# A change to a kernel

A Trainium2 kernel in raw Bass. Each change is traced through the code before it is run; then its result is given, and at the end why.

## The inputs

From the reference program:

~~~python
D_MODEL = 1024
BATCH = 1
SEQ = 1024
DEPTH = 1
DEC_BATCH = 1
DEC_SEQ = 256
PAST_LEN = 128
GRID_W = 64
CHUNK = 128
A_GROUPS = 4
A_WIDTH = 512
A_GC = A_WIDTH // A_GROUPS
POOL_WINDOWS = (2, 4, 8, 16)
B_WIDTH = 512
B_GC = B_WIDTH // len(POOL_WINDOWS)
N_HEADS = 8
N_KV_HEADS = 2
HEAD_DIM = 64
C_WIDTH = N_HEADS * HEAD_DIM
KV_WIDTH = N_KV_HEADS * HEAD_DIM
Q_BLOCK = 128
ROPE_THETA = 10000.0
ROPE_PAIRS_AXIS = HEAD_DIM // 4
D_WIDTH = 512
CONV_W = 3
N_BRANCHES = 4
A_COLS = 2 * A_WIDTH
B_COLS = B_WIDTH
C_COLS = C_WIDTH + 2 * KV_WIDTH
D_COLS = 3 * D_WIDTH
G_COLS = N_BRANCHES * D_MODEL
OFF_A = 0
OFF_B = OFF_A + A_COLS
OFF_C = OFF_B + B_COLS
OFF_D = OFF_C + C_COLS
OFF_G = OFF_D + D_COLS
N_IN = OFF_G + G_COLS
N_EXPERTS = 16
D_FF_EXPERT = 1024
EC_CAPACITY = 2
ALPHA = (2 * DEPTH) ** 0.25
BETA = (8 * DEPTH) ** -0.25
LN_EPS = 1e-5
RMS_EPS = 1e-6
kernel_name = 'hybrid_bidir_encoder_two_groups'
_drawn_inputs = setup_inputs
def setup_inputs(seed: int = 0) -> dict:
    key = jax.random.key(seed)
    ks = iter(jax.random.split(key, 40))
    def nrm(shape, scale):
        return jax.random.normal(next(ks), shape, jnp.float32) * scale
    L, D, E, F = DEPTH, D_MODEL, N_EXPERTS, D_FF_EXPERT
    return {
        'x_prompt': nrm((BATCH, SEQ, D), 1.0),
        'x_sample': nrm((DEC_BATCH, DEC_SEQ, D), 1.0),
        'c_prompt': nrm((BATCH, D), 1.0),
        'c_sample': nrm((DEC_BATCH, D), 1.0),
        'w_ada': nrm((L, D, 6 * D), 0.5 * D ** -0.5),
        'b_ada': nrm((L, 6 * D), 0.02),
        'w_in': nrm((L, D, N_IN), D ** -0.5),
        'a_ln_g': 1.0 + nrm((L, A_WIDTH), 0.02),
        'a_ln_b': nrm((L, A_WIDTH), 0.02),
        'a_ws': nrm((L, A_GROUPS, CHUNK, CHUNK), CHUNK ** -0.5),
        'a_bs': 1.0 + nrm((L, A_GROUPS, CHUNK), 0.02),
        'b_wg': nrm((L, len(POOL_WINDOWS), B_GC, B_GC), B_GC ** -0.5),
        'b_scale': 1.0 + nrm((L, B_WIDTH), 0.02),
        'c_q_g': 1.0 + nrm((L, HEAD_DIM), 0.02),
        'c_k_g': 1.0 + nrm((L, HEAD_DIM), 0.02),
        'd_conv': nrm((L, CONV_W, D_WIDTH), CONV_W ** -0.5),
        'p_a': nrm((L, A_WIDTH, D), A_WIDTH ** -0.5),
        'p_b': nrm((L, B_WIDTH, D), B_WIDTH ** -0.5),
        'p_c': nrm((L, C_WIDTH, D), C_WIDTH ** -0.5),
        'p_d': nrm((L, D_WIDTH, D), D_WIDTH ** -0.5),
        'w_o': nrm((L, D, D), BETA * D ** -0.5),
        'ln1_g': 1.0 + nrm((L, D), 0.02),
        'ln1_b': nrm((L, D), 0.02),
        'r_w': nrm((L, D, E), D ** -0.5),
        'r_b': nrm((L, E), 0.01),
        'e_w1': nrm((L, E, D, F), D ** -0.5),
        'e_w3': nrm((L, E, D, F), D ** -0.5),
        'e_w2': nrm((L, E, F, D), BETA * F ** -0.5),
        'ln2_g': 1.0 + nrm((L, D), 0.02),
        'ln2_b': nrm((L, D), 0.02),
    }
def setup_inputs(seed=0):
    import zlib
    import numpy as np
    out = dict(_drawn_inputs(seed))
    spreads = {}
    factors = {'b_ada': 4.297,
     'a_ln_g': 64.0,
     'a_ln_b': 64.0,
     'a_bs': 60.763,
     'b_scale': 50.0,
     'c_q_g': 48.327,
     'c_k_g': 48.604,
     'ln1_g': 7.636,
     'ln1_b': 7.703,
     'r_b': 64.0,
     'ln2_g': 7.608,
     'ln2_b': 8.024,
     'r_w': 4.212,
     'e_w1': 4.263,
     'e_w3': 3.973,
     'e_w2': 3.961}
    for name, (base, spread) in spreads.items():
        noise = np.random.default_rng([zlib.crc32(name.encode()), seed]).standard_normal(out[name].shape)
        drawn = base * np.exp(spread * noise) if base else spread * noise
        out[name] = __import__('jax').numpy.asarray(drawn.astype(out[name].dtype))
    for name, factor in factors.items():
        out[name] = (out[name] * factor).astype(out[name].dtype)
    return out
~~~

## The kernel

This version passes the check below. Parts that the changes do not touch are left out, as marked.

~~~python
import itertools
from contextlib import ExitStack
import numpy as np
import concourse.bass as bass
from concourse import mybir
F32 = mybir.dt.float32
U32 = mybir.dt.uint32
ALU = mybir.AluOpType
ACT = mybir.ActivationFunctionType
AX = mybir.AxisListType
ds = bass.ds
P = 128
T_PROMPT, T_SAMPLE = 1024, 256
# ... lines 14 to 17 left out
D = 1024
KD = D // P
W_BR = 512
KB = W_BR // P
# ... lines 22 to 29 left out
NE = 16
CAP_P, CAP_S = 2 * T_PROMPT // NE, 2 * T_SAMPLE // NE
CAP = CAP_P + CAP_S
# ... lines 33 to 40 left out
class Chain:
    def __init__(self, eng, sem):
        self.eng, self.sem, self.n, self.base = eng, sem, 0, 0
    def did(self, instruction):
        instruction.then_inc(self.sem, 1)
        self.n += 1
    def settle(self):
        self.eng.wait_ge(self.sem, self.base + self.n)
    def enter(self, i, per_turn):
        self.before, self.per = self.n, per_turn
        self.base, self.n = self.before + i * per_turn, 0
# ... lines 52 to 54 left out
def build(nc, x, c, w_ada, b_ada, w_in, a_ln_g, a_ln_b, a_ws, a_bs, b_wg, b_scale, c_q_g, c_k_g,
          d_conv, p_all, w_o, ln1_g, ln1_b, r_w, r_b, e_w1, e_w3, e_w2, ln2_g, ln2_b,
          rope, inv_count, out):
    with ExitStack() as ctx:
        def sb(name, shape, dt=F32):
            return ctx.enter_context(nc.sbuf_tensor(name, shape, dt))
        def sem(name):
            return ctx.enter_context(nc.semaphore(name))
        def sems(names):
            return [sem(name) for name in names.split()]
# ... lines 65 to 85 left out
        RQ = sb("RQ", [P, 8960])
        RV = sb("RV", [P, 5120])
        RY = sb("RY", [P, 5120])
        RW = sb("RW", [P, 3072])
        RT = sb("RT", [P, 7040])
        RC = sb("RC", [P, 2048])
# ... lines 92 to 120 left out
        PS = ctx.enter_context(nc.psum_tensor("PS", [P, 8, 512], F32))
# ... lines 122 to 138 left out
        HT, KH = T // 2, KD // 2
# ... lines 140 to 148 left out
        s2, s3, s4 = (RT[:, 4288 + 512 * i:4800 + 512 * i].rearrange("p (k n) -> p k n", k=KH) for i in range(3))
# ... lines 150 to 168 left out
        sums, inverse = small[:, 32:36], small[:, 36:40]
# ... lines 170 to 193 left out
        PT, ST = T_PROMPT // P, T_SAMPLE // P
# ... lines 195 to 200 left out
        affT = RT[0:TK, 0:HALF]
# ... lines 202 to 204 left out
        lpart_ps, lpart_sb = PS[:, 6, 128:256], RT[:, 5120:5248]
# ... lines 206 to 208 left out
        top_v, top_f = RT[0:TK, 512:640], RT[0:TK, 640:768]
        top_i = sb("top_i", [TK, CAP_P], U32)
        top_ranks = RT[:, 768:960].rearrange("p (a n) -> p a n", a=2)
        first_wins, index_gap = RT[:, 960:960 + NE], RT[:, 976:976 + NE]
        idx_p, idx_s = sb("idx_p", [P, NE], U32), sb("idx_s", [CAP_S, NE], U32)
        gate_p, gate_s = sb("gate_p", [P, NE]), sb("gate_s", [P, NE])
        get_idx_p, get_idx_s = sb("get_idx_p", [P, 1], U32), sb("get_idx_s", [CAP_S, 1], U32)
        add_idx_p, add_idx_s = sb("add_idx_p", [P, 1], U32), sb("add_idx_s", [P, 1], U32)
        QW = D // 4
# ... lines 218 to 220 left out
        w_half = [RV[:, 0:4096].rearrange("p (k n) -> p k n", k=KD)]
        w_half += [R1[:, 4096 * c:4096 * c + 4096].rearrange("p (k n) -> p k n", k=KD) for c in (4, 3, 2, 1, 0)]
        xg_p, xg_s = RQ[:, 0:D], RQ[0:CAP_S, D:2 * D]
        xgT, gT = (RQ[:, 2048 + 1280 * i:3328 + 1280 * i].rearrange("p (k n) -> p k n", k=KD) for i in range(2))
        g2_p, g2_s = RQ[:, 4608:4608 + D], RQ[:, 5632:5632 + QW]
        out_p, out_s = RQ[:, 5888:6912], RQ[:, 6912:6912 + QW]
        silu = [RQ[:, 7168 + CAP * s:7168 + CAP * (s + 1)] for s in range(2)]
        xt_p = PS[:, 0:2, :].rearrange("p a (b n) -> p (a b) n", n=P)
        xt_s = PS[:, 2, 0:KD * CAP_S].rearrange("p (k n) -> p k n", k=KD)
# ... lines 230 to 235 stand in the diff
        ln2g_b, ln2b_b = row(RY, 0), row(RY, 1)
        y_in = [row(RT, 1 + i) for i in range(5)] + [row(RW, i) for i in range(3)] + [row(RC, i) for i in range(ST)]
        chosen_in, y_spent = row(RY, 2), [row(RY, 3), row(RY, 4)]
        Y_LOADS = ((0,), (1,), (2, 3), (4, 5), (6, 7), (8, 9))
        nth_last = lambda i: i if i < PT else i + 1
        mod2_by_feature, mod2_rows_turned = sems("mod2_by_feature mod2_rows_turned")
        mod2_rows_copied, mod2_rows_stored = sems("mod2_rows_copied mod2_rows_stored")
        row_constants_in, w_o_in, x1_scaled = sems("row_constants_in w_o_in x1_scaled")
        sample_rows_in, router_w_in = sems("sample_rows_in router_w_in")
        y_row_stored, h2_row_stored = [sem("y_row_stored0"), sem("y_row_stored1")], [sem("h2_row_stored0"), sem("h2_row_stored1")]
        merged_tile_taken, w_o_product_done, y_gated, x_added = sems("merged_tile_taken w_o_product_done y_gated x_added")
        var2_ready, rstd2_ready, x1_ready, h2_ready = sems("var2_ready rstd2_ready x1_ready h2_ready")
        h2_turned, h2T_copied, logits_done, logit_max_ready = sems("h2_turned h2T_copied logits_done logit_max_ready")
        route_exp_done, affinity_ready, affinity_turned = sems("route_exp_done affinity_ready affinity_turned")
# ... lines 250 to 262 stand in the diff
        y_tile_in, out_stored = [sem(f"y_tile_in{i}") for i in range(len(Y_LOADS))], sem("out_stored")
        y_landed = [(y_tile_in[n], 16 * len(group)) for n, group in enumerate(Y_LOADS) for i in group]
        last_gains_in = sem("last_gains_in")
        chosen_rows_stored, sample_stored = sems("chosen_rows_stored sample_stored")
        y_summed, y_mean_ready, y_squared, var3_ready = sems("y_summed y_mean_ready y_squared var3_ready")
        rstd3_ready, y_centred, last_ready = sems("rstd3_ready y_centred last_ready")
        h_kept_moved = sem("h_kept_moved")
        pair_weights_in, p_tiles_in = [sem("pair_weights_in0"), sem("pair_weights_in1")], sem("p_tiles_in")
        weight_sums_ready, token_sums_ready = sems("weight_sums_ready token_sums_ready")
        p_sums_ready, y_sums_ready = sems("p_sums_ready y_sums_ready")
        block_done, block_used, gate_ready, merge_added, conv_taken, conv_done = sems("block_done block_used gate_ready merge_added conv_taken conv_done")
        spatial_done, spatial_used, ya_ready = sems("spatial_done spatial_used ya_ready")
        pooled_by_pool, pooled_by_dve = sems("pooled_by_pool pooled_by_dve")
        branch_constants_in = sem("branch_constants_in")
        scores_done, score_max_ready, exp_done = sems("scores_done score_max_ready exp_done")
        inverse_ready, scaled_by_pool, scaled_by_act, prob_turned = sems("inverse_ready scaled_by_pool scaled_by_act prob_turned")
        probT_by_act, probT_by_dve, weighted_done, y_c_ready = sems("probT_by_act probT_by_dve weighted_done y_c_ready")
# ... lines 280 to 283 left out
        def gate_pairs(branch):
            return [Pair("gate", (COL_G + branch * D + 256 * i, COL_G + branch * D + 256 * i + P), 2 * i, branch, i) for i in range(4)]
# ... lines 286 to 301 left out
        def next_block(banks):
            bank = min(range(banks), key=lambda i: last_in_bank[i])
# ... lines 304 to 308 left out
        P_USE = ("p11", "p21", "p22", "p12")
# ... lines 310 to 341 left out
        setup_rows_in, silu_c_done, setup_rows_turned = sems("setup_rows_in silu_c_done setup_rows_turned")
        columns_ready = sem("columns_ready")
        w_ada_in = [sem(f"w_ada_in{m}") for m in range(4)]
        mod_ready_to_multiply, mod_parts_done = sems("mod_ready_to_multiply mod_parts_done")
        mod_parts_copied = sem("mod_parts_copied")
        mod_summed, mod_ready = sems("mod_summed mod_ready")
# ... lines 348 to 350 left out
        ws_in_sem, ws_turned = sems("ws_in_sem ws_turned")
        x_tile_in = [sem("x_tile_in0"), sem("x_tile_in1")]
        var_ready, rstd_ready, xh_ready, xh_turned = sems("var_ready rstd_ready xh_ready xh_turned")
        h_tile_ready, h_joined = sems("h_tile_ready h_joined")
        z1_done, z2_done, z3_done, z_copied, v_gelu_ready = sems("z1_done z2_done z3_done z_copied v_gelu_ready")
        qk_rotated, v_normed, v_ready, qk_turned, qk_copied = sems("qk_rotated v_normed v_ready qk_turned qk_copied")
        vector_own, pool_own = sems("vector_own pool_own")
        block = ctx.enter_context(nc.Block())
# ... lines 359 to 388 left out
        def _(sp):
# ... lines 390 to 460 left out
            sp.dma_start(wo_first, w_o[0:D - P, :].rearrange("(k p) n -> p k n", p=P)).then_inc(w_o_in, 16)
            sp.dma_start(wo_last, w_o[D - P:D, :]).then_inc(w_o_in, 16)
# ... lines 463 to 472 left out
            everywhere(sh2_b[1], mod_rows[1, D:2 * D]).then_inc(sample_rows_in, 16)
            everywhere(sc2_b[1], mod_rows[1, 2 * D:3 * D]).then_inc(sample_rows_in, 16)
# ... lines 475 to 481 left out
            def rows_turn(i, more, between=None):
                for s in range(2):
                    t = 2 * i + s
                    at = sp.snap(256 * i + P * s) if not isinstance(i, int) else 256 * i + P * s
                    if more:
                        sp.wait_ge(x_added, t + 1)
                        sp.dma_start(x_row[s], x[ds(at + 256, P), :]).then_inc(x_tile_in[s], 16)
                    sp.wait_ge(x1_scaled, t + 1)
                    sp.dma_start(y_rows[ds(at, P), :], xa_row[s]).then_inc(y_row_stored[s], 16)
# ... lines 491 to 494 left out
                    sp.dma_start(h2_rows[ds(at, P), :], h2_row[s]).then_inc(h2_row_stored[s], 16)
            HALVES = ((e_w1, 0), (e_w3, 0), (e_w1, 512), (e_w3, 512), (e_w2, 0), (e_w2, 512))
            def load_half(e, c):
                w, lo = HALVES[c]
                sp.dma_start(w_half[c], w[ds(e, 1), :, lo:lo + 512].rearrange("a (k p) n -> p (a k) n", p=P)) \
                  .then_inc(expert_half_in[c], 16)
# ... lines 501 to 520 left out
            for part in (1, 2):
                load_half(0, part)
# ... lines 523 to 531 left out
            for part in (3, 4, 5):
                load_half(0, part)
            everywhere(g2_p, mod_rows[0, 3 * D:4 * D]).then_inc(last_rows_in, 16)
            for j in range(4):
                sp.dma_start(g2_s[32 * j:32 * j + 32, :], mod_rows[1, 3 * D + QW * j:3 * D + QW * (j + 1)]
                             .rearrange("(a n) -> a n", a=1).to_broadcast([32, QW])).then_inc(last_rows_in, 16)
            for s in range(ST):
# ... lines 539 to 546 left out
            sp.wait_ge(sample_ab_done, 1)
            for part in range(4):
                load_half(1, part)
            sp.wait_ge(w2_product_done, 3)
# ... lines 551 to 558 stand in the diff
                sp.dma_start(y_in[t], y_rows[P * t:P * t + P, :]).then_inc(y_landed[t][0], 16)
            for t in range(PT):
                if t == PT - 2:
                    sp.wait_ge(out_s_added, 16 * NE)
                    for i in range(PT, TILES):
                        sp.dma_start(y_in[i], y_rows[P * i:P * i + P, :]).then_inc(y_landed[i][0], 16)
                sp.wait_ge(last_ready, t + 1)
                sp.dma_start(out[P * t:P * t + P, :], y_in[t]).then_inc(out_stored, 16)
            for t in range(PT, TILES):
                sp.wait_ge(last_ready, nth_last(t) + 1)
                sp.dma_start(out[P * t:P * t + P, :], y_in[t]).then_inc(sample_stored, 16)
            sp.wait_ge(out_stored, 16 * PT)
            sp.wait_ge(sample_stored, 16 * ST)
            sp.wait_ge(chosen_rows_stored, 16)
        @block.gpsimd
        def _(pool):
            own = Chain(pool, pool_own)
            columns = itertools.cycle(range(16))
            def carrier():
                at = next(columns)
                own.did(pool.tensor_tensor(carried[:, at:at + 1], half[:, 0:1], half[:, 1:2], ALU.add))
# ... lines 580 to 591 left out
            def turn(i, ahead, front=False):
                for s in range(2):
# ... lines 594 to 599 left out
                    pool.tensor_copy(hT[:, :, ds(i * 256 + s * P, P)], h_tile[s]).then_inc(h_joined, 1)
# ... lines 601 to 605 left out
                    v = vln[:, ds(t, 1), :].rearrange("p a n -> p (a n)")
# ... lines 607 to 634 left out
            for g, w in ((0, WINDOWS[0]), (2, WINDOWS[2])):
# ... lines 636 to 645 left out
                src, dst, a = sum_a, sum_b, 1
                while 2 * a < w:
                    own.settle()
                    own.did(pool.tensor_tensor(dst[:, 2 * a:n - 2 * a], src[:, a:n - 3 * a], src[:, 3 * a:n - a], ALU.add))
                    src, dst, a = dst, src, 2 * a
# ... lines 651 to 659 left out
                for at, lo, m in SEGS:
                    pool.tensor_tensor(y1[:, g, lo + 8:lo + m - 8], src[:, at + 8:at + m - 8], z_pad[:, at + 8:at + m - 8],
                                       ALU.subtract).then_inc(pooled_by_pool, 1)
# ... lines 663 to 666 left out
            def take(i, s):
                carrier()
                pool.tensor_copy(m_tile[s], merged[:, :, ds(256 * i + P * s, P)]).then_inc(merged_tile_taken, 1)
# ... lines 670 to 698 left out
            def gather_first(dst, rows, idx, kept, wait, count):
                indexed(0, ((idx[:, :], kept),), wait, count)
                pool.indirect_dma_start(out=dst, out_offset=None, in_=rows,
                                        in_offset=bass.IndirectOffsetOnAxis(ap=idx[:, 0:1], axis=0)).then_inc(rows_gathered, 16)
            def gather(e, wait, count):
                indexed(e, ((get_idx_p[:, :], idx_p), (get_idx_s[:, :], idx_s)), wait, count)
                for dst, idx in ((xg_p, get_idx_p), (xg_s, get_idx_s)):
                    pool.indirect_dma_start(out=dst, out_offset=None, in_=h2_rows,
                                            in_offset=bass.IndirectOffsetOnAxis(ap=idx[:, 0:1], axis=0)).then_inc(rows_gathered, 16)
            def scatter(e, first=False):
                for idx, kept, ready, added, src, dst in (
# ... lines 710 to 715 left out
                    pool.indirect_dma_start(out=dst, out_offset=bass.IndirectOffsetOnAxis(ap=idx[:, 0:1], axis=0),
                                            in_=src, in_offset=None, compute_op=ALU.add).then_inc(added, 16)
# ... lines 718 to 733 left out
            with pool.Fori(2, NE - 1) as e:
                own.enter(e - 2, per)
# ... lines 736 to 742 left out
            indexed(NE - 1, ((add_idx_p[:, :], idx_p),), out_p_added, 16 * (NE - 1))
            pool.indirect_dma_start(out=chosen_in, out_offset=None, in_=y_rows,
                                    in_offset=bass.IndirectOffsetOnAxis(ap=add_idx_p[:, 0:1], axis=0)).then_inc(rows_gathered, 16)
# ... lines 746 to 749 left out
            pool.indirect_dma_start(out=y_rows.rearrange("t (q n) -> (t q) n", n=QW), out_offset=bass.IndirectOffsetOnAxis(ap=add_idx_s[:, 0:1], axis=0),
                                    in_=out_s, in_offset=None, compute_op=ALU.add).then_inc(out_s_added, 16)
            last_power(PT - 1)
            power2(var3_ready, rstd3_ready, ln_cols(2, 1), PT + 1)
            pool.wait_ge(out_stored, 16 * PT)
            pool.wait_ge(last_ready, PT + 1)
            pool.indirect_dma_start(out=out, out_offset=bass.IndirectOffsetOnAxis(ap=add_idx_p[:, 0:1], axis=0),
                                    in_=out_p, in_offset=None).then_inc(chosen_rows_stored, 16)
            for i in range(PT, TILES):
                last_power(i)
        @block.scalar
        def _(act):
            act.wait_ge(setup_rows_in, 64)
            act.activation(rows_in[0:16, :], rows_in[0:16, :], ACT.Silu).then_inc(silu_c_done, 1)
            def keep_part1(m):
# ... lines 765 to 767 left out
                act.activation(part_sb[m % 2], part_ps[m % 2], ACT.Copy).then_inc(mod_parts_copied, 1)
# ... lines 769 to 774 left out
            def modulate(i, s, group):
                t = 2 * i + s
                act.wait_ge(xh_turned, t + 1)
                if not (isinstance(i, int) and i == 0):
# ... lines 779 to 781 left out
            def keep_qk(i, s, turned=tp):
                act.wait_ge(qk_turned, 2 * i + s + 1)
                act.activation(qT[:, :, ds(i * 256 + s * P, P)], turned[s][:, 0:4, :], ACT.Copy)
                act.activation(kT[:, :, ds(i * 256 + s * P, P)], turned[s][:, 4:6, :], ACT.Copy).then_inc(qk_copied, 1)
            def exp(st):
                v = st.n % 2
                for u in range(2):
# ... lines 789 to 791 left out
                    act.activation(st.prob(u), score_ps[u][:, 0:st.keys], ACT.Exp,
                                   bias=small[:, u:u + 1], scale=HD ** -0.5,
                                   accum_out=sums[:, 2 * v + u:2 * v + u + 1]).then_inc(exp_done, 1)
            def scale(st):
# ... lines 796 to 798 left out
                act.activation(p, p, ACT.Copy, scale=inverse[:, 2 * v + 1:2 * v + 2]).then_inc(scaled_by_act, 1)
            def turn(i, group):
                first = isinstance(i, int) and i == 0
                for s in range(2):
# ... lines 803 to 806 left out
                    act.activation(z_qkv[s][:, 0:512], z1, ACT.Copy).then_inc(z_copied, 1)
# ... lines 808 to 810 left out
                    act.activation(z_qkv[s][:, 512:768], z2, ACT.Copy).then_inc(z_copied, 1)
# ... lines 812 to 843 left out
            def copy_turned(st):
                for f, (u, b0, nb, bank) in enumerate(st.fills[:st.half]):
# ... lines 846 to 848 left out
                    act.activation(probT[st.n % 2][:, b0:b0 + nb, st.heads[u] // 4, :],
                                   PS[:, bank, 0:nb * P].rearrange("p (b n) -> p b n", n=P), ACT.Copy).then_inc(probT_by_act, 1)
            def keep_part(st):
# ... lines 852 to 859 left out
                act.activation(part2_sb, part2_ps[not st.prompt], ACT.Copy).then_inc(mod_parts_copied, 1)
# ... lines 861 to 869 left out
            def pair(pr):
                curve = {"gate": ACT.Sigmoid, "u": ACT.Gelu_apprx_tanh}.get(pr.kind)
                m, src, _ = pr.block["P1"]
# ... lines 873 to 880 left out
                act.activation(part_of(pr, c2), src, ACT.Copy).then_inc(block_used, 1)
                if not pr.n:
                    act.wait_ge(mod2_rows_turned, 1)
                    act.activation(rows_in[0:64, :], modr_ps, ACT.Copy).then_inc(mod2_rows_copied, 1)
# ... lines 885 to 890 left out
                if pr.both:
                    m, src, _ = pr.block["Q1"]
# ... lines 893 to 895 left out
                    act.activation(part_of(pr, d2), src, ACT.Copy).then_inc(block_used, 1)
                if pr.mixed:
                    for q, name in enumerate(MIX):
                        m, src, _ = pr.block[name]
                        act.wait_ge(block_done, m + 1)
                        act.wait_ge(block_used, m)
                        act.activation(quarter_of(y1, q // 2, q % 2), src, ACT.Copy, scale=colT[:, 76 + q // 2:77 + q // 2]).then_inc(block_used, 1)
            for pr in pairs:
                pair(pr)
            def route(part, t):
                s, sample = t % 2, t >= PT
                if part == "x1":
# ... lines 908 to 910 left out
                    act.activation(xa_row[s], (x1s_row if sample else x1_row)[s], ACT.Copy, scale=ALPHA).then_inc(x1_scaled, 1)
                elif part == "h":
# ... lines 913 to 915 left out
                    act.activation(h2sT if sample else h2T[s], h2ts_ps if sample else h2t_ps, ACT.Copy).then_inc(h2T_copied, 1)
                elif part == "part":
                    act.wait_ge(logit_parts_done, t + 1)
                    act.activation(lpart_sb, lparts_ps if sample else lpart_ps, ACT.Copy).then_inc(logit_parts_copied, 1)
                elif part == "aff":
                    act.wait_ge(affinity_turned, t + 1)
                    row, col = t * P // HALF * 32, t * P % HALF
                    act.activation(affT[row:row + NE, col:col + P], affT_ps[row:row + NE, :], ACT.Copy).then_inc(affinity_copied, 1)
# ... lines 924 to 928 left out
            act.activation(m_tile[0], merged[:, :, 0:P], ACT.Copy).then_inc(first_merged_tile_taken, 1)
            act.wait_ge(affT_filled, 1)
            route("x1", 0)
            for t in range(PT - 2):
# ... lines 933 to 936 left out
                route("part", t)
# ... lines 938 to 941 left out
            route("part", PT - 2)
# ... lines 943 to 945 left out
            act.activation(m_tile[1], merged[:, :, T - P:T], ACT.Copy).then_inc(merged_tile_taken, 1)
# ... lines 947 to 950 left out
            route("part", PT - 1)
# ... lines 952 to 959 left out
            for s in range(ST):
                act.wait_ge(w_o_product_done, PT + s + 1)
                act.activation(x1s_row[s], y_ps[s], ACT.Copy).then_inc(sample_y_kept, 1)
            def silu_of(e, j, n):
# ... lines 964 to 970 stand in the diff
                if more:
                    act.wait_ge(xg_p_turned, e + 2)
                    act.activation(xgT[:, :, 0:CAP_P], xt_p, ACT.Copy).then_inc(xgT_p_copied, 1)
            route("x1", PT)
            act.wait_ge(xg_p_turned, 1)
            act.activation(xgT[:, :, 0:CAP_P], xt_p, ACT.Copy).then_inc(xgT_p_copied, 1)
            silu_of(0, 0, CAP_P)
            route("h", PT)
            route("part", PT)
# ... lines 980 to 986 left out
            route("part", PT + 1)
            silu_of(0, 4, CAP_P)
            route("exp", PT + 1)
            silu_of(0, 5, CAP_P)
            route("aff", PT + 1)
            silu_of(0, 6, CAP_P)
# ... lines 993 to 1003 stand in the diff
            def squared(i):
                act.wait_ge(y_mean_ready, i + 1)
                if i >= 2:
                    act.wait_ge(y_squared, i - 1)
                act.activation(y_spent[i % 2], y_in[i], ACT.Square, bias=last_cols(i)[:, 1:2], accum_out=last_cols(i)[:, 2:3]).then_inc(y_squared, 1)
# ... lines 1009 to 1027 left out
        @block.vector
        def _(dve):
            own = Chain(dve, vector_own)
            def norm_stats(src, cols, bn, n):
                for j in range(n // 512):
                    own.did(dve.bn_stats(bn[:, 6 * j:6 * j + 6], src[:, 512 * j:512 * j + 512]))
# ... lines 1034 to 1042 left out
            def ln_x_apply(s, tile_before, rs_count, first):
# ... lines 1044 to 1047 left out
                dve.tensor_scalar(xh[s], x_in[s], cols[:, 0:1], cols[:, 7:8], ALU.subtract, ALU.mult).then_inc(xh_ready, 1)
# ... lines 1049 to 1079 left out
            def invert(st, u):
                at = 2 * (st.n % 2) + u
                dve.wait_ge(exp_done, 2 * st.n + u + 1)
                dve.reciprocal(inverse[:, at:at + 1], sums[:, at:at + 1]).then_inc(inverse_ready, 1)
# ... lines 1084 to 1170 left out
            def copy_turned(st, f):
                u, b0, nb, bank = st.fills[st.half + f]
# ... lines 1173 to 1212 left out
            def summed(pr, name):
                m, src, _ = pr.block[name]
# ... lines 1215 to 1232 left out
            def gated(pr, k):
# ... lines 1234 to 1242 left out
                else:
                    m, src, _ = pr.block[P_USE[k]]
# ... lines 1245 to 1251 left out
            def p_summed(pr, name):
                m, src, _ = pr.block[name]
# ... lines 1254 to 1272 left out
            def y_block_sums(b):
                y, sums, half = y_of[b], y_sums[b], KB // 2
# ... lines 1275 to 1313 left out
            def pooling(g):
# ... lines 1315 to 1325 left out
                src, dst, a = sum_a, sum_b, 1
                while 2 * a < w:
                    own.settle()
                    own.did(dve.tensor_tensor(dst[:, 2 * a:n - 2 * a], src[:, a:n - 3 * a], src[:, 3 * a:n - a], ALU.add))
                    src, dst, a = dst, src, 2 * a
# ... lines 1331 to 1428 left out
            def stats(src, cols, done):
# ... lines 1430 to 1435 left out
                dve.tensor_scalar(cols[:, 7:8], cols[:, 1:2], LN_EPS, None, ALU.add).then_inc(done, 1)
# ... lines 1437 to 1440 left out
            def spread(dst, cols, offset, done):
                dve.scalar_tensor_tensor(out=dst, in0=dst, scalar=cols[:, 7:8], in1=offset,
                                         op0=ALU.mult, op1=ALU.add).then_inc(done, 1)
# ... lines 1444 to 1536 left out
            def share_sum(j):
                f, bank = 2 * j + 2, 2 * j
                dve.wait_ge(gate_ready, GATES + 2 * j + 2)
                dve.wait_ge(merged_tile_taken, TILES - 1)
                own.did(dve.tensor_tensor(share_gate, share_gate, PS[:, bank:bank + 2, T_SAMPLE:2 * T_SAMPLE], ALU.mult))
# ... lines 1542 to 1545 left out
            for r in range(0, CAP_P, 8):
                sort_round(slice(0, 64), HALF, r, CAP_P)
# ... lines 1548 to 1557 left out
            own.did(dve.tensor_tensor(index_gap, top_ranks[:, 1, 0:NE], flip_ps[:, 1, :], ALU.subtract))
            dve.tensor_tensor(gate_p[:, :], top_ranks[:, 0, 0:NE], flip_ps[:, 0, :], ALU.max).then_inc(choice_ready, 1)
            own.settle()
            own.did(dve.tensor_tensor(index_gap, index_gap, first_wins, ALU.mult))
# ... lines 1562 to 1568 stand in the diff
                if not (isinstance(e, int) and e == 0):
                    dve.wait_ge(out_s_added, 16 * e)
                dve.scalar_tensor_tensor(out=out_s, in0=os_ps, scalar=gate_s[:, ds(e, 1)], in1=g2_s,
                                         op0=ALU.mult, op1=ALU.mult).then_inc(out_s_ready, 1)
            def prompt_out(e, done, between=None):
                for h in range(2):
                    if h and between:
                        between()
                    dve.wait_ge(w2_product_done, done + h)
                    if h == 0 and not (isinstance(e, int) and e == 0):
                        dve.wait_ge(out_p_added, 16 * e)
                    last = dve.scalar_tensor_tensor(out=out_p[:, 512 * h:512 * h + 512], in0=op_ps[h], scalar=gate_p[:, ds(e, 1)],
                                                    in1=g2_p[:, 512 * h:512 * h + 512], op0=ALU.mult, op1=ALU.mult)
                    if h == 0:
                        own.did(last)
                last.then_inc(out_p_ready, 1)
# ... lines 1585 to 1597 stand in the diff
            sample_norm(1, 0)
            gated_silu(0, 0, CAP_P)
            sample_norm(1, 1)
# ... lines 1601 to 1612 left out
            for r in (0, 8):
                sort_round(slice(64, 96), T_SAMPLE, r, CAP_S)
            gated_silu(0, 6, CAP_P)
            for r in (16, 24):
                sort_round(slice(64, 96), T_SAMPLE, r, CAP_S)
# ... lines 1618 to 1626 left out
            dve.tensor_copy(gate_s[:, :], top_ranks[:, 0, 64:64 + NE]).then_inc(sample_choice_ready, 1)
            dve.tensor_scalar(idx_q[:, :], top_ranks[:, 1, 64:64 + NE], 4.0, quarter[:, 0:1], ALU.mult, ALU.add).then_inc(sample_choice_ready, 1)
            dve.tensor_copy(idx_s[:, :], top_ranks[0:CAP_S, 1, 64:64 + NE]).then_inc(sample_choice_ready, 1)
# ... lines 1630 to 1636 stand in the diff
            prompt_out(0, 1, sample_g)
            dve.wait_ge(sample_choice_ready, 1)
            sample_out(0, 3)
# ... lines 1640 to 1647 stand in the diff
                dve.tensor_scalar(last_cols(i)[:, 1:2], last_cols(i)[:, 0:1], -1.0 / D, None, ALU.mult).then_inc(y_mean_ready, 1)
            def centred(i):
                dve.wait_ge(y_squared, i + 1)
                dve.tensor_scalar(last_cols(i)[:, 3:4], last_cols(i)[:, 2:3], 1.0 / D, LN_EPS, ALU.mult, ALU.add).then_inc(var3_ready, 1)
                y = y_in[i]
                dve.scalar_tensor_tensor(out=y, in0=y, scalar=last_cols(i)[:, 1:2], in1=ln2g_b,
                                         op0=ALU.add, op1=ALU.mult).then_inc(y_centred, 1)
            def finished(i):
                dve.wait_ge(rstd3_ready, nth_last(i) + 1)
                dve.wait_ge(y_centred, i + 1)
                y = y_in[i]
                dve.scalar_tensor_tensor(out=y, in0=y, scalar=last_cols(i)[:, 3:4], in1=ln2b_b,
# ... lines 1660 to 1666 stand in the diff
                own.did(dve.scalar_tensor_tensor(out=out_p[:, cols], in0=op_ps[h], scalar=gate_p[:, NE - 1:NE], in1=g2_p[:, cols],
                                                 op0=ALU.mult, op1=ALU.mult))
                own.settle()
                own.did(dve.tensor_tensor(out_p[:, cols], out_p[:, cols], chosen_in[:, cols], ALU.add))
                own.settle()
                own.did(dve.bn_stats(bn2[:, 6 * h:6 * h + 6], out_p[:, cols]))
            for j in range(KD):
# ... lines 1674 to 1692 left out
                elif j == 7:
                    finished(3)
                    mean(6)
                    centred(5)
# ... lines 1697 to 1703 stand in the diff
            finished(7)
            chosen_half(0)
            chosen_half(1)
# ... lines 1707 to 1712 left out
            centre(out_p, out_p, cols, ln2g_b)
# ... lines 1714 to 1716 left out
            spread(out_p, cols, ln2b_b, last_ready)
# ... lines 1718 to 1721 left out
        @block.tensor
        def _(pe):
# ... lines 1724 to 1779 left out
            def turn(i, more=True):
                first = isinstance(i, int) and i == 0
                for s in range(2):
# ... lines 1783 to 1786 left out
                    for dst, lo, n, done, freed, cnt in ((z1, 0, 512, z1_done, z_copied, 2 * t - 1), (z2, 512, 256, z2_done, z_copied, 2 * t),
# ... lines 1788 to 1790 left out
                        elif dst is not z1:
                            pe.wait_ge(wz_in[1 if dst is z2 else 2], 16)
# ... lines 1793 to 1797 left out
                        last.then_inc(done, 1)
# ... lines 1799 to 2027 left out
            def share(f, at={}):
                bank = f - 2
# ... lines 2030 to 2033 left out
                if bank < 4:
                    pe.wait_ge(y_gated, PT - 1 if bank < 2 else PT)
# ... lines 2036 to 2066 left out
            def turn_xp(e):
                pe.wait_ge(rows_gathered, 32 * e + (32 if not isinstance(e, int) or e else 16))
# ... lines 2069 to 2078 left out
            def gated_pair(e, j, m, n, wait):
                c = 2 * (j // 4) + m
                if wait and j % 4 == 0:
                    pe.wait_ge(expert_half_in[c], 16 * e + 16)
                for k in range(KD):
                    last = pe.matmul(ab_ps[j % 2][:, m, 0:n], w_half[c][:, k, (j % 4) * P:(j % 4 + 1) * P], xgT[:, k, 0:n],
                                     start=k == 0, stop=k == KD - 1)
                return last
            def sample_product(e):
                for k in range(KD):
                    for j in range(4):
                        last = pe.matmul(os_ps[32 * j:32 * j + 32, :], gT[:, k, CAP_P:CAP], w_half[4 + j // 2][:, k, QW * (j % 2):QW * (j % 2) + QW],
                                         start=k == 0, stop=k == KD - 1)
                last.then_inc(w2_product_done, 1)
            def prompt_product(e, between=None, at={}):
                for h in range(2):
                    if h and between:
                        between()
                    for k in range(KD):
                        if (h, k) in at:
# ... lines 2099 to 2104 stand in the diff
                for j in range(KD):
                    pe.wait_ge(gT_ready, 8 * e + j - 1)
# ... lines 2107 to 2112 stand in the diff
                pe.wait_ge(out_s_ready, e)
                for h in range(2):
# ... lines 2115 to 2122 stand in the diff
                pe.transpose(top_ps[:, 1, 64:96], top_f[64:96, :], ident[64:96, 64:96]).then_inc(top_turned, 1)
            between = {
                (0, 1): lambda: turn_h(0, PT, h2s_row, h2ts_ps), (1, 0): lambda: logits_part(0, PT, [h2sT, h2sT], lparts_ps),
# ... lines 2126 to 2128 left out
            pe.wait_ge(sample_y_kept, ST)
            turn_xp(0)
            pe.wait_ge(xgT_p_copied, 1)
            for j in range(KD):
                if j >= 2:
                    pe.wait_ge(gT_ready, j - 1)
                for m in range(2):
                    last = gated_pair(0, j, m, CAP_P, True)
                    if m:
                        last.then_inc(ab_done, 1)
                    if (j, m) in between:
                        between[j, m]()
            turn_top()
            for h in range(2):
                pe.wait_ge(expert_half_in[4 + h], 16)
            pe.wait_ge(gT_ready, 8)
            pe.wait_ge(choice_ready, 2)
            def sample_gated():
# ... lines 2147 to 2155 left out
                last.then_inc(sample_ab_done, 1)
            def turn_sample_g():
                pe.wait_ge(sample_g_ready, 1)
# ... lines 2159 to 2212 left out
~~~

## The check

Each version is built for the chip and then run in the instruction-level simulator with its race detector on. The run must end, and the outputs must be finite and agree with the reference within bounds. A version can fail by a data race, a semaphore race, a deadlock, NaN or inf, wrong values, a read of memory that it has not written, or a refusal by the build. The simulator fills memory that was never written with NaN and refuses most reads of bytes that still belong to an earlier tile. The race detector takes semaphore waits and drains, with what follows from them, as order. Queue order serves between TensorE's matmuls and transposes, except in the row-tile case below; on another engine it does not order a compute instruction's write after an earlier compute instruction's read, whatever the distance. It also counts as data races, when nothing orders them, two engines on one PSUM bank and 32-partition quadrant, reads included; two matmuls from different row tiles of one tiling mode into one bank and quadrant; and two Pool instructions in which different Q7 cores both read or both write the same 16 partitions, the cores being counted from each operand's start partition. A wait on an engine's compute instruction covers its earlier compute instructions. Most reads of SBUF or PSUM bytes last written under another tensor's name are refused, padding included.

## Change 1, to the kernel above

~~~diff
--- before.py
+++ after.py
@@ -230,6 +230,18 @@
         ab_ps = [PS[:, 3 + s, 0:2 * CAP].rearrange("p (a n) -> p a n", a=2) for s in range(2)]
         op_ps = [PS[:, 5 + h, :] for h in range(2)]
         os_ps = PS[:, 7, 0:QW]
+        HP, HF = P // 2, KD // 2
+        block_ps = [PS[:, bank, :] for bank in (0, 1, 5, 6)]
+        w2_sum = [r.rearrange("p (k n) -> p k n", k=HF) for r in (RT[:, 0:2048], RT[:, 2048:4096], RT[:, 4096:6144], RC[:, :])]
+        g_sum = [RW[:, 2048 + 256 * i:2304 + 256 * i].rearrange("p (k n) -> p k n", k=HF) for i in range(4)]
+        first_and_u3, right_cols, left_cols, crossed6_5 = (RW[:, 512 * i:512 * i + 512] for i in range(4))
+        crossed3_1 = RT[:, 6144:6656]
+        g11, g12 = gT[:, 0:HF, 0:HP], gT[:, HF:KD, 0:HP]
+        g21, g22 = gT[:, 0:HF, HP:P], gT[:, HF:KD, HP:P]
+        u11, u21 = w_half[4][:, 0:HF, :], w_half[4][:, HF:KD, :]
+        u12, u22 = w_half[5][:, 0:HF, :], w_half[5][:, HF:KD, :]
+        silus_before = lambda e: 0 if isinstance(e, int) and e == 0 else 13 * e - 4
+        w2_before = lambda e: 5 * e - 2
         abs_ps = PS[:, 3, :].rearrange("p (m n) -> p m n", m=2)
         silu_s = RQ[:, 7488:7488 + QW]
         gs_ps = PS[:, 4, 0:QW].rearrange("p (c q n) -> p c q n", c=2, q=4)
@@ -250,13 +262,13 @@
         affinity_copied = sem("affinity_copied")
         top_found, top_turned, top_copied, ramp_and_half2_reversed = sems("top_found top_turned top_copied ramp_and_half2_reversed")
         choice_ready, sample_choice_ready, sample_y_kept = sems("choice_ready sample_choice_ready sample_y_kept")
-        sample_ab_done, sample_silu_done, sample_g_ready = sems("sample_ab_done sample_silu_done sample_g_ready")
+        sample_ab_done, w2_sums_ready, sample_g_ready = sems("sample_ab_done w2_sums_ready sample_g_ready")
         sample_g_turned, sample_gT_ready = sems("sample_g_turned sample_gT_ready")
         affT_filled, router_zeroed, logit_parts_done = sems("affT_filled router_zeroed logit_parts_done")
         logit_parts_copied, first_merged_tile_taken = sems("logit_parts_copied first_merged_tile_taken")
         expert_half_in = [sem(f"expert_half_in{c}") for c in range(6)]
         rows_gathered, xg_p_turned, xgT_p_copied, xgT_s_copied = sems("rows_gathered xg_p_turned xgT_p_copied xgT_s_copied")
-        ab_done, silu_done, gT_ready, w2_product_done = sems("ab_done silu_done gT_ready w2_product_done")
+        ab_done, silu_or_part_copied, gT_ready, w2_product_done = sems("ab_done silu_or_part_copied gT_ready w2_product_done")
         out_p_ready, out_s_ready, last_rows_in = sems("out_p_ready out_s_ready last_rows_in")
         out_p_added, out_s_added = sems("out_p_added out_s_added")
         xg_s_turned = sem("xg_s_turned")
@@ -551,8 +563,8 @@
             for part in (4, 5):
                 load_half(1, part)
             with sp.Fori(2, NE) as e:
-                for part, (done, n) in enumerate(((ab_done, 4), (ab_done, 4), (ab_done, 8), (ab_done, 8), (w2_product_done, 2), (w2_product_done, 3))):
-                    sp.wait_ge(done, (8 * e - 8 if done is ab_done else 3 * e - 3) + n)
+                for part, (done, n) in enumerate(((ab_done, 4), (ab_done, 4), (ab_done, 8), (ab_done, 8), (w2_product_done, 3), (w2_product_done, 5))):
+                    sp.wait_ge(done, (8 * e - 8 if done is ab_done else w2_before(e - 1)) + n)
                     load_half(e, part)
             sp.wait_ge(out_p_added, 16 * (NE - 1))
             for t in range(PT):
@@ -964,7 +976,7 @@
                 act.wait_ge(ab_done, 8 * e + j + 1)
                 if not (isinstance(e, int) and e == 0 and j < 2):
                     act.wait_ge(gT_ready, 8 * e + j - 1)
-                act.activation(silu[j % 2][:, 0:n], ab_ps[j % 2][:, 0, 0:n], ACT.Silu).then_inc(silu_done, 1)
+                act.activation(silu[j % 2][:, 0:n], ab_ps[j % 2][:, 0, 0:n], ACT.Silu).then_inc(silu_or_part_copied, 1)
             def expert(e, more):
                 for j in range(KD):
                     silu_of(e, j, CAP)
@@ -993,11 +1005,16 @@
             silu_of(0, 7, CAP_P)
             act.wait_ge(sample_ab_done, 1)
             act.wait_ge(gT_ready, 8)
-            act.activation(silu_s, abs_ps[:, 0, :], ACT.Silu).then_inc(sample_silu_done, 1)
+            act.activation(silu_s, abs_ps[:, 0, :], ACT.Silu).then_inc(silu_or_part_copied, 1)
             act.wait_ge(xg_p_turned, 2)
             act.activation(xgT[:, :, 0:CAP_P], xt_p, ACT.Copy).then_inc(xgT_p_copied, 1)
             with act.Fori(1, NE - 1) as e:
                 expert(e, True)
+                for block, src, dst, to in ((2, block_ps[0][0:HP, :], first_and_u3, 0), (2, block_ps[0][0:HP, :], crossed3_1, HP),
+                                            (4, block_ps[2][0:HP, :], crossed6_5, HP), (4, block_ps[2][HP:P, :], crossed6_5, 0),
+                                            (5, block_ps[3][HP:P, :], crossed3_1, 0)):
+                    act.wait_ge(w2_product_done, w2_before(e) + block)
+                    act.activation(dst[to:to + HP, :], src, ACT.Copy).then_inc(silu_or_part_copied, 1)
             def summed(i):
                 act.wait_ge(*y_landed[i])
                 act.activation(y_in[i], y_in[i], ACT.Copy, accum_out=last_cols(i)[:, 0:1]).then_inc(y_summed, 1)
@@ -1562,7 +1579,7 @@
             own.settle()
             dve.tensor_tensor(idx_p[:, :], index_gap, flip_ps[:, 1, :], ALU.add).then_inc(choice_ready, 1)
             def gated_silu(e, j, n):
-                dve.wait_ge(silu_done, 8 * e + j + 1)
+                dve.wait_ge(silu_or_part_copied, silus_before(e) + j + 1)
                 dve.tensor_tensor(gT[:, j, 0:n], silu[j % 2][:, 0:n], ab_ps[j % 2][:, 1, 0:n], ALU.mult).then_inc(gT_ready, 1)
             def sample_out(e, done):
                 dve.wait_ge(w2_product_done, done)
@@ -1585,13 +1602,60 @@
             def xs_copied(e):
                 dve.wait_ge(xg_s_turned, e + 1)
                 dve.tensor_copy(xgT[:, :, CAP_P:CAP], xt_s).then_inc(xgT_s_copied, 1)
-            def expert(e, more, between=None):
+            def w2_sums(e, i):
+                dst = w2_sum[i]
+                a, b = ((u12, u11), (u22, w2_sum[0]), (u22, u12), (u21, w2_sum[1]))[i]
+                if i == 0:
+                    for c in (4, 5):
+                        dve.wait_ge(expert_half_in[c], 16 * e + 16)
+                else:
+                    dve.wait_ge(w2_sums_ready, 8 * e - 8 + i)
+                dve.tensor_tensor(dst, a, b, ALU.subtract).then_inc(w2_sums_ready, 1)
+            def g_sums(e):
+                s1, s2, s3, s4 = g_sum
+                dve.wait_ge(gT_ready, 8 * e + 8)
+                dve.tensor_tensor(s3, g11, g21, ALU.subtract).then_inc(w2_sums_ready, 1)
+                dve.tensor_tensor(s1, g21, g22, ALU.add).then_inc(w2_sums_ready, 1)
+                dve.wait_ge(w2_sums_ready, 8 * e - 8 + 6)
+                dve.tensor_tensor(s2, s1, g11, ALU.subtract).then_inc(w2_sums_ready, 1)
+                dve.wait_ge(w2_sums_ready, 8 * e - 8 + 7)
+                dve.tensor_tensor(s4, g12, s2, ALU.subtract).then_inc(w2_sums_ready, 1)
+            def blocks_out(e):
+                low, high = slice(0, HP), slice(HP, P)
+                done, copied = w2_before(e), silus_before(e) + 8
+                dve.wait_ge(w2_product_done, done + 2)
+                dve.wait_ge(silu_or_part_copied, copied + 2)
+                own.did(dve.tensor_tensor(first_and_u3[high, :], crossed3_1[high, :], block_ps[0][high, :], ALU.add))
+                dve.wait_ge(silu_or_part_copied, copied + 3)
+                own.settle()
+                own.did(dve.tensor_tensor(first_and_u3[high, :], first_and_u3[high, :], crossed6_5[high, :], ALU.add))
+                own.settle()
+                own.did(dve.tensor_tensor(left_cols, first_and_u3, block_ps[1], ALU.add))
+                dve.wait_ge(silu_or_part_copied, copied + 4)
+                own.did(dve.tensor_tensor(right_cols, first_and_u3, block_ps[2], ALU.add))
+                own.settle()
+                own.did(dve.tensor_tensor(right_cols[low, :], right_cols[low, :], crossed6_5[low, :], ALU.add))
+                dve.wait_ge(out_p_added, 16 * e)
+                own.did(dve.scalar_tensor_tensor(out=out_p[:, 0:512], in0=left_cols, scalar=gate_p[:, ds(e, 1)],
+                                                 in1=g2_p[:, 0:512], op0=ALU.mult, op1=ALU.mult))
+                dve.wait_ge(w2_product_done, done + 5)
+                own.settle()
+                own.did(dve.tensor_tensor(right_cols[low, :], right_cols[low, :], block_ps[3][low, :], ALU.add))
+                dve.wait_ge(silu_or_part_copied, copied + 5)
+                own.settle()
+                own.did(dve.tensor_tensor(right_cols[low, :], right_cols[low, :], crossed3_1[low, :], ALU.add))
+                own.settle()
+                dve.scalar_tensor_tensor(out=out_p[:, 512:D], in0=right_cols, scalar=gate_p[:, ds(e, 1)],
+                                         in1=g2_p[:, 512:D], op0=ALU.mult, op1=ALU.mult).then_inc(out_p_ready, 1)
+            def expert(e):
                 for j in range(KD):
                     gated_silu(e, j, CAP)
-                if more:
-                    xs_copied(e + 1)
-                sample_out(e, 3 * e + 1)
-                prompt_out(e, 3 * e + 2, between)
+                    if 3 <= j < 7:
+                        w2_sums(e, j - 3)
+                g_sums(e)
+                xs_copied(e + 1)
+                sample_out(e, w2_before(e) + 1)
+                blocks_out(e)
             for piece in range(4):
                 sample_norm(0, piece)
             dve.wait_ge(choice_ready, 2)
@@ -1630,7 +1694,7 @@
             dve.wait_ge(last_rows_in, 80)
             def sample_g():
                 xs_copied(0)
-                dve.wait_ge(sample_silu_done, 1)
+                dve.wait_ge(silu_or_part_copied, 9)
                 dve.tensor_tensor(silu_s, silu_s, abs_ps[:, 1, :], ALU.mult).then_inc(sample_g_ready, 1)
                 dve.wait_ge(sample_g_turned, 1)
                 dve.tensor_copy(gT[:, :, CAP_P:CAP].rearrange("p (q c) n -> p c q n", c=2), gs_ps).then_inc(sample_gT_ready, 1)
@@ -1640,8 +1704,8 @@
             xs_copied(1)
             dve.wait_ge(last_gains_in, 32)
             with dve.Fori(1, NE - 1) as e:
-                own.enter(e - 1, 1)
-                expert(e, True)
+                own.enter(e - 1, 8)
+                expert(e)
                 own.leave(NE - 2)
             def mean(i):
                 dve.wait_ge(y_summed, i + 1)
@@ -1660,7 +1724,7 @@
                                          op0=ALU.mult, op1=ALU.add).then_inc(last_ready, 1)
             def chosen_half(h):
                 cols = slice(512 * h, 512 * h + 512)
-                dve.wait_ge(w2_product_done, 3 * NE - 1 + h)
+                dve.wait_ge(w2_product_done, w2_before(NE - 1) + 2 + h)
                 if not h:
                     dve.wait_ge(out_p_added, 16 * (NE - 1))
                     dve.wait_ge(rows_gathered, 32 * NE + 16)
@@ -1697,7 +1761,7 @@
                     finished(4)
                     mean(7)
             centred(6)
-            sample_out(NE - 1, 3 * NE - 2)
+            sample_out(NE - 1, w2_before(NE - 1) + 1)
             finished(5)
             centred(7)
             finished(6)
@@ -2099,6 +2163,20 @@
                             at[h, k]()
                         last = pe.matmul(op_ps[h], gT[:, k, 0:CAP_P], w_half[4 + h][:, k, :], start=k == 0, stop=k == KD - 1)
                     last.then_inc(w2_product_done, 1)
+            def block_products(e):
+                s1, s2, s3, s4 = g_sum
+                t1_, t2_, t3_, t4_ = w2_sum
+                for n, (dst, low, high, sums) in enumerate(zip(block_ps, ((g11, u11), (g12, u21), (s2, t2_)), ((s3, t3_), (g22, t4_), (s1, t1_)), (5, 5, 7))):
+                    pe.wait_ge(w2_sums_ready, 8 * e - 8 + sums)
+                    for k in range(HF):
+                        for at, (g, w) in ((0, low), (HP, high)):
+                            last = pe.matmul(dst[at:at + HP, :], g[:, k, :], w[:, k, :], start=k == 0, stop=k == HF - 1)
+                    last.then_inc(w2_product_done, 1)
+                pe.wait_ge(w2_sums_ready, 8 * e)
+                for k in range(HF // 2):
+                    for at, kk in ((0, k), (HP, HF // 2 + k)):
+                        last = pe.matmul(block_ps[3][at:at + HP, :], s4[:, kk, :], u22[:, kk, :], start=k == 0, stop=k == HF // 2 - 1)
+                last.then_inc(w2_product_done, 1)
             def expert(e, more):
                 pe.wait_ge(xgT_p_copied, e + 1)
                 pe.wait_ge(xgT_s_copied, e + 1)
@@ -2107,6 +2185,7 @@
                     for m in range(2):
                         last = gated_pair(e, j, m, CAP, True)
                     last.then_inc(ab_done, 1)
+                pe.wait_ge(out_p_ready, e)
                 if more:
                     turn_xp(e + 1)
                     turn_xs(e + 1)
@@ -2115,8 +2194,11 @@
                     pe.wait_ge(expert_half_in[4 + h], 16 * e + 16)
                 pe.wait_ge(gT_ready, 8 * e + 8)
                 sample_product(e)
-                pe.wait_ge(out_p_ready, e)
-                prompt_product(e)
+                if more:
+                    pe.wait_ge(xgT_p_copied, e + 2)
+                    block_products(e)
+                else:
+                    prompt_product(e)
             def turn_top():
                 pe.wait_ge(top_found, 2)
                 pe.transpose(top_ps[:, 0, 64:96], top_v[64:96, :], ident[64:96, 64:96])
~~~

### Trace

1. The diff, in order.
- Views: `block_ps` on banks 0, 1, 5, 6; `w2_sum` on RT 0:6144 and RC; `g_sum` on RW 2048:3072; four 512-column views on RW 0:2048; `crossed3_1` on RT 6144:6656; quarter views g and u; `silus_before`, `w2_before`.
- Semaphores: `w2_sums_ready` replaces `sample_silu_done`; `silu_or_part_copied` replaces `silu_done`.
- SP: w2 load thresholds in the expert loop.
- ACT: renamed increments, plus five block copies per middle expert.
- DVE: renamed waits, `w2_sums`, `g_sums`, `blocks_out`, a new `expert`, `own.enter(e - 1, 8)`, new final thresholds.
- PE: `block_products`; the `out_p_ready` wait moves ahead of `turn_xp`; new wait on `xgT_p_copied`.

2. Counts of `w2_product_done`. Expert 0 gives 3. Middle experts give 1 sample + 3 blocks + 1 = 5. `w2_before(1)` = 3, `w2_before(2)` = 8, `w2_before(15)` = 73 = 3 + 14·5. The last expert raises 74 (sample), 75, 76; `sample_out` waits 74 and `chosen_half` 75 and 76. These agree.

3. Counts of `silu_or_part_copied`. Expert 0 gives 8, the sample silu is the ninth, and `sample_g` waits 9. Each middle turn gives 8 + 5 = 13: `silus_before(1)` = 9, (2) = 22, (15) = 191. ACT issues eight silus before its five copies, so `silus_before(e) + 8 + n` names copy n. ACT is the sole incrementer and, by the Trainium skill's "PSUM — Partial Sum Buffer", its queue is strict FIFO. No second source can meet these waits.

4. Chain count. `own.did` in `blocks_out`: two on `first_and_u3`, `left_cols`, `right_cols`, its low half, `out_p` left, then two more low-half adds: 8. The last instruction increments `out_p_ready` instead. This equals the 8 in `own.enter`.

5. The algebra. t1 = u12−u11, t2 = u22−t1, t3 = u22−u12, t4 = u21−t2 (sign reversed from the usual). s3 = g11−g21, s1 = g21+g22, s2 = s1−g11, s4 = g12−s2. Block 0 holds P1 = g11·u11 low and P7 = s3·t3 high; block 1 P2 low and P4 high; block 2 P6 = s2·t2 low and P5 = s1·t1 high; block 3 the two k-halves of P3 = s4·u22.
- `left_cols`: low P1+P2; high P1+P7+P6+P4. Correct with t4's sign.
- `right_cols`: high P1+P7+P6+P5; low P1+P6+P5+P3, P3 from its direct half and its crossed half. Correct.

6. Is each sum ready? Order is t1..t4 = 1..4, s3 = 5, s1 = 6, s2 = 7, s4 = 8. Blocks 0 and 1 wait 5, block 2 waits 7, block 3 waits `8 * e`, which is 8e−8+8. On DVE, i = 1 waits 1, i = 2 waits 2, i = 3 waits 3, s2 waits 6, s4 waits 7. Each read-after-write has a wait.

7. Can a weight load overwrite a weight still read? Part 4 of expert 2 waits 3+3 = 6: sample 4, block 0 5, block 1 6. u11 and u21 have their last PE reads there, and PE had waited for sum 5, which covers DVE's reads for t1 and t4. Part 5 waits 8, the last product, after u22. Both hold.

8. Banks 0 and 1 are `xt_p` too. In expert e PE transposes e+1 into them, ACT's copy is number e+2, and `pe.wait_ge(xgT_p_copied, e + 2)` stands before `block_products`. In the other direction, `turn_xp(e + 1)` follows `pe.wait_ge(out_p_ready, e)`, raised by the last instruction of `blocks_out(e - 1)`, which is behind waits on all five copies and on `own`. Banks 5 and 6 have the same protection.

9. Do ACT and DVE meet in a bank quadrant? Bank 0: DVE reads the high half after both low copies. Bank 5: DVE reads the whole bank after `copied + 4`. Bank 6: DVE reads partitions 0-63 while ACT may read 64-127. The Trainium skill's PSUM page measures different quadrants of one bank as clean. Block 1 is read after `copied + 3`, whose copy waited `w2_before + 4`, so product 3 has ended.

10. Two groups in one bank with `start`: their outputs lie at partitions 0-63 and 64-127. The skill's PSUM page limits the clearing to quadrants written, so neither clears the other. Both use all 128 rows, so no row tiles arise.

11. Write after read on DVE. t1's read is covered by wait 2, t2's by wait 6, s1's by wait 7, s2's by PE's wait for 8e and then `done + 5`. `right_cols` is read by the final instruction of e−1; the next write follows a product that PE issues only after `out_p_ready` e. ACT's writes to the crossed views are gated by the same products. gT is rewritten after `done + 5`.

12. Deadlock? DVE at j = 3 waits parts 4 and 5 of e; SP's loads depend only on products of e−1. PE's earlier `out_p_ready` wait needs `blocks_out(e - 1)`, which needs ACT's copies for e−1, and these need only PE's own earlier products. Pool's scatter is after that. No cycle is visible.

13. Operands. Two-SBUF inputs start together at 0 or at 64, so the hang case of "VectorE: DVE Perf Modes" does not arise. ACT copies move 64 partitions between 0 and 64; the PSUM input and SBUF output are each legal. Shapes match: 4×512 weights, 4×64 gates.

14. Who used RT, RW, RC before? `top_ranks` is read for `idx_q` and `idx_s`; PE's wait on the later `sample_g_ready`, then DVE's on `sample_g_turned`, covers them. `lpart_sb` is long consumed. The layouts holding `xa_row` and earlier RC data are left out, so their last DMA reads cannot be placed. Afterwards, y_in loads wait for `out_p_added` 16·15, behind `blocks_out(14)`. Every new view is written before it is read.

15. Weighing. No printed line gives a fault. The riskiest access is the product into banks 0 and 1 over `xt_p`, closed by `pe.wait_ge(xgT_p_copied, e + 2)` and `pe.wait_ge(out_p_ready, e)`. What remains is the unprinted earlier use of RT, RW and RC around expert 1, a possible race. The forecast is a pass.

Verdict before the run: it passes the check (chance of passing: 77 in 100).

### Result

The version passed the check.

## Why change 1 passed

A near version failed with a data race:

~~~text
PsumBankConflict: PSUM bank conflict (core 0): DVE READ(PS) and the earlier Activation READ(PS) both use PSUM bank 5, partitions 64-95, and nothing orders them: the earlier instruction is Activation instruction #582 and engine DVE is only synchronized with Activation instructions through #581.
Prior Instruction I-2416 : ACT Activation wait:S[w2_product_done]>=R[Activation_tmp_2411] out=[dt.float32@RW_set+1536:[[3072, 64], [1, 512]]] in=[dt.float32@PS_set+264704:[[4096, 64], [1, 512]], 0, 1, 0] func=ActivationFunctionType.Copy  update:S[silu_or_part_copied]++1
[cut]
~~~

From that version to this one (the hunks that bear on the fault; 7 others are left out):

~~~diff
--- before.py
+++ after.py
@@ -1629,9 +1630,8 @@
                 own.settle()
                 own.did(dve.tensor_tensor(first_and_u3[high, :], first_and_u3[high, :], crossed6_5[high, :], ALU.add))
-                dve.wait_ge(w2_product_done, done + 4)
-                own.settle()
-                own.did(dve.tensor_tensor(right_cols, first_and_u3, block_ps[2], ALU.add))
+                own.settle()
                 own.did(dve.tensor_tensor(left_cols, first_and_u3, block_ps[1], ALU.add))
                 dve.wait_ge(silu_or_part_copied, copied + 4)
+                own.did(dve.tensor_tensor(right_cols, first_and_u3, block_ps[2], ALU.add))
                 own.settle()
                 own.did(dve.tensor_tensor(right_cols[low, :], right_cols[low, :], crossed6_5[low, :], ALU.add))
~~~

The tightest place is PSUM bank 5, `block_ps[2]`. ACT copies its low half and then its high half (`block_ps[2][HP:P, :]`, the fourth copy of a turn), while DVE reads the whole bank for `right_cols`. The rule, stated in the task's check and enforced by the message, is that two engines on one bank and 32-partition quadrant, reads included, must be ordered. Here `dve.wait_ge(silu_or_part_copied, copied + 4)` stands before `own.did(dve.tensor_tensor(right_cols, first_and_u3, block_ps[2], ALU.add))`, so both copies have ended.

The near version waited only for `w2_product_done, done + 4` there and read the bank before its `copied + 4` wait. Its message names exactly that: a DVE read and an Activation read to `RW_set+1536`, which is `crossed6_5`, on bank 5, partitions 64-95, with DVE synchronised one Activation instruction short. Its last wait on Activation, `copied + 3`, covered only the low-half copy.

The count also holds: eight silus and the sample silu make 9, so `13 * e - 4` gives 9 for expert 1 and 22 for expert 2.

On a chip. No chip run of this version is shown, and a pass in the simulator leaves that open.

The trace in hindsight. The forecast was right. Step 9 decided it, with the count of step 3: DVE reads bank 5 "after `copied + 4`", the very order the near version lacked. Steps 2, 3 and 4 recount correctly: 73 for expert 15, 191 silus and copies before it, 8 chained instructions. Step 14 rested on left-out lines for the earlier users of RT, RW and RC; the pass settles that doubt for the simulator, as it does the bank 0 and 1 reuse of step 8 and the deadlock question of step 12.

To carry over. When two engines both read one PSUM bank, find the wait that puts the second engine's read after the last copy touching the same 32-partition quadrant, not merely after the matmul that filled it; recount that wait's threshold when increments share one semaphore.
